# Block-doubling triangular inverse in the delta-rule pair: half-width update products, packed PSUM placement and new semaphore counts

A Trainium2 kernel in raw Bass, reviewed for correctness before it was run.

## The reference

~~~python
import math
import jax, jax.numpy as jnp
from jax import lax
import numpy as np
D_MODEL = 2048
BATCH = 1
SEQ = 256
DEPTH = 1
CONV_DIM = D_MODEL
CONV_WIDTH = 3
GDN_K_HEADS = 16
GDN_V_HEADS = 32
GDN_K_DIM = D_MODEL // GDN_K_HEADS
GDN_V_DIM = D_MODEL // GDN_V_HEADS
GDN_QK_WIDTH = GDN_K_HEADS * GDN_K_DIM
GDN_V_WIDTH = GDN_V_HEADS * GDN_V_DIM
GDN_CONV_WIDTH = 4
GDN_CHUNK = 64
FOX_HEADS = 16
FOX_DIM = D_MODEL // FOX_HEADS
FOX_WIDTH = FOX_HEADS * FOX_DIM
Q_BLOCK = 128
D_FF = 4 * D_MODEL
LN_EPS = 1e-5
NORM_EPS = 1e-6
DEEPNORM_ALPHA = (2 * DEPTH) ** 0.25
DEEPNORM_BETA = (8 * DEPTH) ** -0.25
SPLIT_SIZES = (CONV_DIM, CONV_DIM, CONV_DIM,
               GDN_QK_WIDTH, GDN_QK_WIDTH, GDN_V_WIDTH, GDN_V_WIDTH,
               GDN_V_HEADS, GDN_V_HEADS,
               FOX_WIDTH, FOX_WIDTH, FOX_WIDTH, FOX_HEADS,
               D_MODEL, D_MODEL, D_MODEL)
IN_WIDTH = sum(SPLIT_SIZES)
kernel_name = 'hybrid_conv_gdn_fox_gated_merge_deepnorm_adaln'
def layer_norm(x, g, b):
    xf = x.astype(jnp.float32)
    mu = jnp.mean(xf, axis=-1, keepdims=True)
    var = jnp.mean(jnp.square(xf - mu), axis=-1, keepdims=True)
    return ((xf - mu) * lax.rsqrt(var + LN_EPS) * g + b).astype(x.dtype)
def causal_depthwise_conv(x, w):
    width = w.shape[0]
    seq = x.shape[1]
    xp = jnp.pad(x, ((0, 0), (width - 1, 0), (0, 0)))
    out = xp[:, 0:seq] * w[0]
    for i in range(1, width):
        out = out + xp[:, i:i + seq] * w[i]
    return out
def l2_normalize(t):
    tf = t.astype(jnp.float32)
    return tf * lax.rsqrt(jnp.sum(tf * tf, axis=-1, keepdims=True) + NORM_EPS)
def short_conv_branch(b_gate, c_gate, h, conv_w):
    return b_gate * causal_depthwise_conv(c_gate * h, conv_w)
def chunked_gated_delta_rule(q, k, v, beta, g):
    bsz, seq, heads, dk = q.shape
    dv = v.shape[-1]
    n_chunks = seq // GDN_CHUNK
    def chunks(t):
        t = t.reshape((bsz, n_chunks, GDN_CHUNK, heads) + t.shape[3:])
        return jnp.moveaxis(t, 3, 1)
    q = chunks(q) * (dk ** -0.5)
    k = chunks(k)
    v = chunks(v)
    beta = chunks(beta)
    g = jnp.cumsum(chunks(g), axis=-1)
    tril = jnp.tril(jnp.ones((GDN_CHUNK, GDN_CHUNK), dtype=bool))
    strict = jnp.tril(jnp.ones((GDN_CHUNK, GDN_CHUNK), dtype=bool), k=-1)
    decay = jnp.exp(jnp.where(tril, g[..., :, None] - g[..., None, :], -jnp.inf))
    k_beta = k * beta[..., None]
    lower = jnp.where(strict, jnp.einsum('bhncd,bhnsd->bhncs', k_beta, k) * decay, 0.0)
    eye = jnp.eye(GDN_CHUNK, dtype=lower.dtype)
    rhs = jnp.concatenate([v * beta[..., None], k_beta * jnp.exp(g)[..., None]], axis=-1)
    sol = lax.linalg.triangular_solve(lower + eye, rhs, left_side=True, lower=True, unit_diagonal=True)
    u = sol[..., :dv]
    w = sol[..., dv:]
    intra = jnp.where(tril, jnp.einsum('bhncd,bhnsd->bhncs', q, k) * decay, 0.0)
    q_decay = q * jnp.exp(g)[..., None]
    k_state = k * jnp.exp(g[..., -1:] - g)[..., None]
    chunk_decay = jnp.exp(g[..., -1])
    def step(state, xs):
        u_i, w_i, qd_i, intra_i, ks_i, cd_i = xs
        v_new = u_i - jnp.einsum('bhck,bhkv->bhcv', w_i, state)
        o_i = jnp.einsum('bhck,bhkv->bhcv', qd_i, state) + jnp.einsum('bhcs,bhsv->bhcv', intra_i, v_new)
        state = state * cd_i[..., None, None] + jnp.einsum('bhck,bhcv->bhkv', ks_i, v_new)
        return state, o_i
    xs = tuple(jnp.moveaxis(t, 2, 0) for t in (u, w, q_decay, intra, k_state, chunk_decay))
    state0 = jnp.zeros((bsz, heads, dk, dv), jnp.float32)
    _, o = lax.scan(step, state0, xs)
    return jnp.transpose(o, (1, 0, 3, 2, 4)).reshape(bsz, seq, heads, dv)
def gated_deltanet_branch(q, k, v, z, b_logit, a_logit, conv_w, a_log, dt_bias, norm_w):
    bsz, seq, _ = q.shape
    qkv = jax.nn.silu(causal_depthwise_conv(jnp.concatenate([q, k, v], axis=-1), conv_w))
    q, k, v = jnp.split(qkv, [GDN_QK_WIDTH, 2 * GDN_QK_WIDTH], axis=-1)
    rep = GDN_V_HEADS // GDN_K_HEADS
    q = jnp.repeat(l2_normalize(q.reshape(bsz, seq, GDN_K_HEADS, GDN_K_DIM)), rep, axis=2)
    k = jnp.repeat(l2_normalize(k.reshape(bsz, seq, GDN_K_HEADS, GDN_K_DIM)), rep, axis=2)
    v = v.reshape(bsz, seq, GDN_V_HEADS, GDN_V_DIM).astype(jnp.float32)
    beta = jax.nn.sigmoid(b_logit.astype(jnp.float32))
    g = -jnp.exp(a_log.astype(jnp.float32)) * jax.nn.softplus(a_logit.astype(jnp.float32) + dt_bias.astype(jnp.float32))
    o = chunked_gated_delta_rule(q, k, v, beta, g)
    o = o * lax.rsqrt(jnp.mean(o * o, axis=-1, keepdims=True) + NORM_EPS) * norm_w
    o = o * jax.nn.silu(z.reshape(bsz, seq, GDN_V_HEADS, GDN_V_DIM).astype(jnp.float32))
    return o.reshape(bsz, seq, GDN_V_WIDTH).astype(z.dtype)
def forgetting_attention_branch(q, k, v, f_logit, f_bias):
    bsz, seq, _ = q.shape
    def heads(t):
        return t.reshape(bsz, seq, FOX_HEADS, FOX_DIM).transpose(0, 2, 1, 3)
    q, k, v = heads(q), heads(k), heads(v)
    log_f = jax.nn.log_sigmoid(f_logit.astype(jnp.float32) + f_bias.astype(jnp.float32))
    cum = jnp.cumsum(log_f, axis=1).transpose(0, 2, 1)
    scale = FOX_DIM ** -0.5
    outs = []
    for blk in range(seq // Q_BLOCK):
        q0, q1 = blk * Q_BLOCK, (blk + 1) * Q_BLOCK
        s = jnp.einsum('bhqd,bhkd->bhqk', q[:, :, q0:q1], k[:, :, :q1],
                       preferred_element_type=jnp.float32) * scale
        s = s + cum[:, :, q0:q1, None] - cum[:, :, None, :q1]
        causal = (q0 + jnp.arange(Q_BLOCK))[:, None] >= jnp.arange(q1)[None, :]
        p = jax.nn.softmax(jnp.where(causal, s, -jnp.inf), axis=-1)
        outs.append(jnp.einsum('bhqk,bhkd->bhqd', p.astype(v.dtype), v[:, :, :q1]))
    o = jnp.concatenate(outs, axis=2)
    return o.transpose(0, 2, 1, 3).reshape(bsz, seq, FOX_WIDTH)
def setup_inputs(seed: int = 0) -> dict:
    key = jax.random.key(seed)
    ks = jax.random.split(key, 24)
    f32 = jnp.float32
    def nrm(k, shape, scale):
        return jax.random.normal(k, shape, f32) * scale
    x = nrm(ks[0], (BATCH, SEQ, D_MODEL), 1.0)
    c = nrm(ks[1], (BATCH, D_MODEL), 1.0)
    w_ada = nrm(ks[2], (DEPTH, D_MODEL, 6 * D_MODEL), 0.5 * D_MODEL ** -0.5)
    b_ada = nrm(ks[3], (DEPTH, 6 * D_MODEL), 0.02)
    w_in = nrm(ks[4], (DEPTH, D_MODEL, IN_WIDTH), D_MODEL ** -0.5)
    conv_w = nrm(ks[5], (DEPTH, CONV_WIDTH, CONV_DIM), CONV_WIDTH ** -0.5)
    gdn_conv_w = nrm(ks[6], (DEPTH, GDN_CONV_WIDTH, 2 * GDN_QK_WIDTH + GDN_V_WIDTH), GDN_CONV_WIDTH ** -0.5)
    gdn_a_log = jnp.log(jax.random.uniform(ks[7], (DEPTH, GDN_V_HEADS), f32, 1.0, 16.0))
    dt = jnp.exp(jax.random.uniform(ks[8], (DEPTH, GDN_V_HEADS), f32, math.log(1e-3), math.log(1e-1)))
    gdn_dt_bias = dt + jnp.log(-jnp.expm1(-dt))
    gdn_norm_w = 1.0 + nrm(ks[9], (DEPTH, GDN_V_DIM), 0.02)
    fox_f_bias = jax.random.uniform(ks[10], (DEPTH, FOX_HEADS), f32, 1.0, 4.0)
    w_branch_a = nrm(ks[11], (DEPTH, CONV_DIM, D_MODEL), DEEPNORM_BETA * CONV_DIM ** -0.5)
    w_branch_b = nrm(ks[12], (DEPTH, GDN_V_WIDTH, D_MODEL), DEEPNORM_BETA * GDN_V_WIDTH ** -0.5)
    w_branch_c = nrm(ks[13], (DEPTH, FOX_WIDTH, D_MODEL), DEEPNORM_BETA * FOX_WIDTH ** -0.5)
    w_o = nrm(ks[14], (DEPTH, D_MODEL, D_MODEL), DEEPNORM_BETA * D_MODEL ** -0.5)
    ln1_g = 1.0 + nrm(ks[15], (DEPTH, D_MODEL), 0.02)
    ln1_b = nrm(ks[16], (DEPTH, D_MODEL), 0.02)
    w_ff1 = nrm(ks[17], (DEPTH, D_MODEL, D_FF), D_MODEL ** -0.5)
    w_ff2 = nrm(ks[18], (DEPTH, D_FF, D_MODEL), DEEPNORM_BETA * D_FF ** -0.5)
    ln2_g = 1.0 + nrm(ks[19], (DEPTH, D_MODEL), 0.02)
    ln2_b = nrm(ks[20], (DEPTH, D_MODEL), 0.02)
    return {'x': x, 'c': c, 'w_ada': w_ada, 'b_ada': b_ada, 'w_in': w_in, 'conv_w': conv_w,
            'gdn_conv_w': gdn_conv_w, 'gdn_a_log': gdn_a_log, 'gdn_dt_bias': gdn_dt_bias,
            'gdn_norm_w': gdn_norm_w, 'fox_f_bias': fox_f_bias, 'w_branch_a': w_branch_a,
            'w_branch_b': w_branch_b, 'w_branch_c': w_branch_c, 'w_o': w_o, 'ln1_g': ln1_g,
            'ln1_b': ln1_b, 'w_ff1': w_ff1, 'w_ff2': w_ff2, 'ln2_g': ln2_g, 'ln2_b': ln2_b}
def reference(x, c, w_ada, b_ada, w_in, conv_w, gdn_conv_w, gdn_a_log, gdn_dt_bias, gdn_norm_w,
              fox_f_bias, w_branch_a, w_branch_b, w_branch_c, w_o, ln1_g, ln1_b, w_ff1, w_ff2,
              ln2_g, ln2_b):
    split_points = np.cumsum(SPLIT_SIZES)[:-1].tolist()
    c_act = jax.nn.silu(c)
    for l in range(DEPTH):
        mod = c_act @ w_ada[l] + b_ada[l]
        shift1, scale1, gate1, shift2, scale2, gate2 = jnp.split(mod[:, None, :], 6, axis=-1)
        u = x * (1 + scale1) + shift1
        (cb, cc, ch, gq, gk, gv, gz, gb, ga, fq, fk, fv, ff, ma, mb, mc) = jnp.split(
            u @ w_in[l], split_points, axis=-1)
        y_a = short_conv_branch(cb, cc, ch, conv_w[l])
        y_b = gated_deltanet_branch(gq, gk, gv, gz, gb, ga, gdn_conv_w[l], gdn_a_log[l],
                                    gdn_dt_bias[l], gdn_norm_w[l])
        y_c = forgetting_attention_branch(fq, fk, fv, ff, fox_f_bias[l])
        merged = (jax.nn.sigmoid(ma) * (y_a @ w_branch_a[l])
                  + jax.nn.sigmoid(mb) * (y_b @ w_branch_b[l])
                  + jax.nn.sigmoid(mc) * (y_c @ w_branch_c[l]))
        x = layer_norm(DEEPNORM_ALPHA * x + gate1 * (merged @ w_o[l]), ln1_g[l], ln1_b[l])
        u = x * (1 + scale2) + shift2
        h = jnp.square(jax.nn.relu(u @ w_ff1[l]))
        x = layer_norm(DEEPNORM_ALPHA * x + gate2 * (h @ w_ff2[l]), ln2_g[l], ln2_b[l])
    return x
_drawn_inputs = setup_inputs
def setup_inputs(seed=0):
    import zlib
    import numpy as np
    out = dict(_drawn_inputs(seed))
    spreads = {}
    factors = {'b_ada': 3.296,
     'gdn_a_log': 8.0,
     'gdn_dt_bias': 5.622,
     'gdn_norm_w': 64.0,
     'fox_f_bias': 50.088,
     'ln1_g': 2.731,
     'ln1_b': 2.889,
     'ln2_g': 8.485,
     'ln2_b': 8.362,
     'w_branch_c': 2.789}
    for name, (base, spread) in spreads.items():
        noise = np.random.default_rng([zlib.crc32(name.encode()), seed]).standard_normal(out[name].shape)
        drawn = base * np.exp(spread * noise) if base else spread * noise
        out[name] = __import__('jax').numpy.asarray(drawn.astype(out[name].dtype))
    for name, factor in factors.items():
        out[name] = (out[name] * factor).astype(out[name].dtype)
    return out
~~~

## The kernel before

This version passed the check below.

Parts that the change does not touch are left out, as marked.

~~~python
import concourse.bass as bass
from concourse import mybir
from contextlib import ExitStack
import math
F32 = mybir.dt.float32
F32R = mybir.dt.float32r
ALU = mybir.AluOpType
ACT = mybir.ActivationFunctionType
P = 128
S = 256
MT = S // P
D = 2048
KT = D // P
NC = 512
NCH = D // NC
BPC = NC // P
UK = 2
UPJ = KT // UK
RAWS = 4
PARTS = 4
LEAD = 3
DFF = 4 * D
VH = 32
DV = D // VH
CH = 64
NCK = S // CH
FH = 16
KPC = BPC
VPC = NC // DV
PAIRS = KPC // 2
LEVELS = 5
TAPS_A, TAPS_G = 3, 4
LN_EPS, NORM_EPS = 1e-5, 1e-6
LOG_TERMS = 8
ALPHA = 2.0 ** 0.25
BIG = 1e30
NMOD = 6 * NCH
NMOD_FIRST = 2 * NCH
OFF_CB, OFF_CC, OFF_CH = 0, D, 2 * D
OFF_GQ, OFF_GK, OFF_GV, OFF_GZ = 3 * D, 4 * D, 5 * D, 6 * D
OFF_BA = 7 * D
OFF_FQ = 7 * D + 2 * VH
OFF_FK, OFF_FV, OFF_F = OFF_FQ + D, OFF_FQ + 2 * D, OFF_FQ + 3 * D
OFF_MA = OFF_F + FH
NSM = 2 * VH + FH
MAIN_JOBS = (OFF_GQ, OFF_GK, OFF_GV, OFF_GZ, OFF_FQ, OFF_FK, OFF_FV, OFF_CC, OFF_CH, OFF_CB)
J_GQ, J_GK, J_GV, J_GZ, J_FQ, J_FK, J_FV, J_CC, J_CH, J_CB = range(10)
MAIN_UNITS = len(MAIN_JOBS) * UPJ
MODS = (NMOD - NMOD_FIRST) // NCH
MAIN_RAW = MAIN_UNITS + MODS * UPJ
MOD_START = 17
R_MAIN = NMOD_FIRST * UPJ
R_MERGE = R_MAIN + NCH * MAIN_RAW
R_OUT = R_MERGE + 3 * NCH * 2 * UPJ
R_FF = R_OUT + NCH * UPJ
J_MERGE = NCH * len(MAIN_JOBS)
J_OUT = J_MERGE + 3 * NCH * 2
J_FF = J_OUT + NCH
FFQ = DFF // D
FF_JOBS = 2 * NCH
# ... lines 61 to 100 left out
def layer_program(nc, x, c, w_ada, b_ada, w_in, conv_w, gdn_conv_w, gdn_a_log, gdn_dt_bias,
# ... lines 102 to 104 left out
    with ctx:
        base = (nc.sbuf_base + 31) // 32 * 32
        top = [0]
        def sb(name, shape, dt=F32, at=None):
# ... lines 109 to 112 left out
            assert base + at + size <= nc.sbuf_usable_end, (name, at, size, nc.sbuf_usable_end)
            return nc.alloc_sbuf_tensor_at(name, shape, dt, offset=base + at)
        def flat(t):
            return t[:, :, :].rearrange("p a b -> p (a b)")
        raw = sb("raw", [P, RAWS, UK, NC])
        w_hi = sb("w_hi", [P, PARTS, UK, NC], F32R)
# ... lines 119 to 126 left out
        chunk_upper = sb("chunk_upper", [P, P])
        level_mask = sb("level_mask", [P, LEVELS + 1, P])
        causal_big = sb("causal_big", [P, P])
        mod = sb("mod", [P, 6 * KT])
# ... lines 131 to 151 left out
        QC = sb("QC", [P, BPC, S])
        KC = sb("KC", [P, BPC, S])
        VC = sb("VC", [P, BPC, S])
        FV = VC[:, :, :].rearrange("p (m b) s -> p m (b s)", m=MT)
        SZ = sb("SZ", [P, MT, NC])
        ktok = sb("ktok", [P, MT, NC])
        vtok = sb("vtok", [P, MT, NC])
        FQ = sb("FQ", [P, BPC, S])
        FK = sb("FK", [P, BPC, S])
        X = [dict() for _ in range(2)]
        for e in range(2):
            for n in ("V", "KB", "IT", "L", "B", "T", "TT"):
                X[e][n] = sb(f"{n}{e}", [P, 4, P])
            X[e]["VB"] = X[e]["L"][:, 0:2, :].rearrange("p a (b c) -> p (a b) c", c=DV)
# ... lines 166 to 172 left out
        SC = sb("SC", [P, KPC, 3 * P], at=at0)
        BI = sb("BI", [P, KPC, 3 * P], at=at0 + 4 * KPC * 3 * P)
        PT = sb("PT", [P, KPC, 3 * P], at=at0 + 8 * KPC * 3 * P)
        osq = [X[1]["T"], X[1]["TT"]]
        norm_tmp = [flat(X[e][n]) for n in ("B", "T") for e in range(2)]
        slots_made = []
        x_sb = sb("x_sb", [P, MT, D], at=y_at)
# ... lines 180 to 193 left out
        xr = sb("xr", [P, MT, D], at=y_at + 16384)
        gate_b = sb("gate_b", [P, D], at=y_at + 32768)
        ln_g = sb("ln_g", [P, D], at=y_at + 40960)
        ln_b = sb("ln_b", [P, D], at=tmp_at + 49152)
        stats = sb("stats", [P, MT, NCH, 6], at=tmp_at + 57344)
        aggr = sb("aggr", [P, MT, 2], at=tmp_at + 57344 + 256)
        rstd = sb("rstd", [P, MT], at=tmp_at + 57344 + 288)
        turned2 = stage
        acc = [ctx.enter_context(nc.psum_tensor(f"acc{p}", [P, MT, NC], F32)) for p in range(2)]
        bank = [ctx.enter_context(nc.psum_tensor(f"bank{p}", [P, NC], F32)) for p in range(4)]
        def signal(name, per=1):
            return Signal(ctx.enter_context(nc.semaphore(name)), per)
        raw_ready = [signal(f"raw_ready{s}") for s in range(RAWS)]
        raw_free, hi_ready, lo_ready, units_used = (
            signal(n) for n in ("raw_free", "hi_ready", "lo_ready", "units_used"))
        acc_free = [signal(f"acc_free{p}") for p in range(2)]
        own = {n: ctx.enter_context(nc.semaphore(f"{n}_order")) for n in ("act", "dve", "pool")}
        met = {n: signal(f"{n}_met") for n in ("pe", "act", "dve", "pool")}
        x_in, p_in, ws_in, ln_in, stored, slots_granted = (
            signal(n) for n in ("x_in", "p_in", "ws_in", "ln_in", "stored", "slots_granted"))
        N = {}
        for name, per in dict(
                rows_turned=1, rows_in=1, macc_first=1, mcol_first=1, mod_first=1, x_turned=1, u_made=1,
                u_hi_made=1, u_lo_made=1, small_done=1, small_in=1, small_neg=1, small_exp=1, small_sp=1, logs_made=1,
                sums_done=1, sums_in=1, decay_left=1, ln_var=1, ln_rstd=1, ln_ready=1,
                macc_ready=MODS, mcol_done=MODS, mod_made=MODS,
                turned=3, conv_made=3, silu_made=3, sq_made=1, ssq_done=1, rn_made=1, qk_made=1,
                tok_done=2, k_tok_in=1, v_tok_in=1,
                kk_done=4, gb_done=4, d_made=4, decay_made=4, low_made=4, it_made=4, it_masked=4,
                low_turned=4, l_made=4, b_made=4 * (LEVELS + 1), t1_made=4, t1_turned=4, tt1_made=4,
                v_done=4 * LEVELS, v_made=4 * LEVELS, dtt_done=4 * LEVELS, dt_done=4 * LEVELS,
                tt_made=4 * LEVELS, t_made=4 * LEVELS, kb_made=4, vb_made=4,
                wt_done=4, wt_made=4, u_done=4, uu_made=4,
                ws_done=4 * NCK, qs_done=4 * NCK, vs_made=4 * NCK, o1_made=4 * NCK,
                in_done=4 * NCK, su_done=4 * NCK, s_made=4 * NCK, s_zero=4, o_made=4 * NCK,
                osq_made=MT, rms_in=1, rms_out=1, rms_used=1, yb_tok=MT, yb_turned=1, yb_made=1,
                f_turned=2, f_made=2, fv_made=1, cum_done=1, bias_made=1, scores_done=1, fmax_made=1,
                fexp_made=1, prob_made=1, prob_turned=1, probT_made=1, yc_done=1, yc_made=1,
                c_turned=3, cc_made=1, ch_made=1, conv3_made=1, ya_made=1,
                y_hi=1, y_lo=1, z_turned=1, z_hi_made=1, z_lo_made=1, gate_done=1, gate_made=1,
                x1_turned=1, x1_scaled=1, u2_hi=1, u2_lo=1, squared=NCH, h_turned=NCH, h_hi=NCH,
                h_lo=UPJ).items():
            N[name] = signal(name, per)
        fences = {n: signal(f"{n}_fence", 6) for n in ("pe", "act", "dve", "pool")}
        block = ctx.enter_context(nc.Block())
        w_in_t = w_in[0].rearrange("(k p) n -> p k n", p=P)
        w_ada_t = w_ada[0].rearrange("(k p) n -> p k n", p=P)
        w_br_t = [w[0].rearrange("(k p) n -> p k n", p=P) for w in (w_branch_a, w_branch_b, w_branch_c)]
        w_o_t = w_o[0].rearrange("(k p) n -> p k n", p=P)
        w_ff1_t = w_ff1[0].rearrange("(k p) n -> p k n", p=P)
        w_ff2_t = w_ff2[0].rearrange("(k p) n -> p k n", p=P)
        def meet(eng, me, n, order=None):
            if order is not None:
                order.after()
            eng.sem_inc(met[me].sem, 1)
            for other in met:
                if other != me:
                    eng.wait_ge(met[other].sem, n)
        def fence(eng, me, i, n, order=None):
            if order is not None:
                order.after()
            eng.sem_inc(fences[me].sem, 1)
            for other in fences:
                if other != me:
                    eng.wait_ge(fences[other].sem, fences[other].value(i, n))
        def bank4(b):
            return bank[b][:, :].rearrange("p (a b) -> p a b", a=4)
        def job_wait(eng, j):
            eng.wait_ge(units_used.sem, j * UPJ + (PARTS + UPJ))
        @block.sync
        def _(sp):
            sp.dma_start(rows[0:6 * KT, 0, :], b_ada[0].rearrange("(r p) -> r p", p=P)).then_inc(p_in.sem, 16)
            taps = gdn_conv_w[0].rearrange("w (r p) -> (w r) p", p=P)
            for h in range(2):
                sp.dma_start(rows[0:96, 1 + h, :], taps[96 * h:96 * h + 96, :]).then_inc(p_in.sem, 16)
            sp.dma_start(rows[0:TAPS_A * KT, 3, :], conv_w[0].rearrange("w (r p) -> (w r) p", p=P)).then_inc(p_in.sem, 16)
            sp.dma_start(rows[0:KT, 4, :], c[0].rearrange("(r p) -> r p", p=P)).then_inc(p_in.sem, 16)
            for at, n, src in ((0, VH, gdn_a_log), (VH, VH, gdn_dt_bias), (2 * VH, FH, fox_f_bias)):
                sp.dma_start(gpar[:, at:at + n], src[0].partition_broadcast(P)).then_inc(p_in.sem, 16)
            sp.dma_start(norm_w[:, :], gdn_norm_w[0].partition_broadcast(P)).then_inc(p_in.sem, 16)
            def load(r, rl, src, k0, col):
                if not isinstance(col, int):
                    col = sp.snap(col)
                if not isinstance(k0, int):
                    k0 = sp.snap(k0)
                sp.wait_ge(raw_free.sem, r + 1)
                sp.sem_inc(slots_granted.sem, 1)
                sp.dma_start(raw[:, rl % RAWS, :, :], src[:, bass.ds(k0, UK), bass.ds(col, NC)]
                             ).then_inc(raw_ready[rl % RAWS].sem, 16)
            with sp.Fori(0, NMOD_FIRST) as i:
                for u in range(UPJ):
                    load(i * UPJ + u, u, w_ada_t, UK * u, i * NC)
            sp.dma_start(x_sb[:, :, :], x[0].rearrange("(m p) n -> p m n", p=P)).then_inc(x_in.sem, 16)
            sp.dma_start(ws[:, :, 0:2 * VH], w_in_t[:, :, OFF_BA:OFF_BA + 2 * VH]).then_inc(ws_in.sem, 16)
            sp.dma_start(ws[:, :, 2 * VH:NSM], w_in_t[:, :, OFF_F:OFF_F + FH]).then_inc(ws_in.sem, 16)
            with sp.Fori(0, NCH) as i:
                r = 0
                for u in range(MAIN_UNITS):
# ... lines 292 to 321 left out
        def _(pool):
# ... lines 323 to 339 left out
            for t in (chunk_upper, chunk_ones):
                v = t[:, :].rearrange("p (b c) -> p b c", c=CH)
                keep(v, [[-CH, 2], [0, CH]], 0, 1)
                keep(v, [[CH, 2], [0, CH]], CH - 1, -1)
            keep(chunk_upper[:, :], [[1, P]], 0, -1)
            keep(half_rows[:, 0, :], [[0, P]], CH - 1, -1)
            keep(half_rows[:, 1, :], [[0, P]], -CH, 1)
            keep(causal_big[:, :], [[-1, P]], 0, 1, BIG)
            for l in range(LEVELS + 1):
                s = 1 << l
                v = level_mask[:, l, :].rearrange("p (b h c) -> p b h c", h=2, c=s)[:, :, 0, :]
# ... lines 351 to 358 left out
            with pool.Fori(0, NCH) as i:
# ... lines 360 to 364 left out
                for pair in range(PAIRS):
                    fence(pool, "pool", i, 3 + pair, o)
                    for e in range(2):
                        k = 2 * pair + e
                        xe = X[e]
                        def scale_by(n, width):
                            return cur[:, n, :, 2 * k:2 * k + 2].unsqueeze(3).broadcast_to([P, MT, 2, width])
                        wait("l_made", k + 1)
                        mask = [level_mask[:, l, :].unsqueeze(1).broadcast_to([P, 4, P]) for l in range(LEVELS + 1)]
# ... lines 374 to 383 left out
                    for l in range(LEVELS):
                        for e in range(2):
# ... lines 386 to 389 left out
                            else:
                                wait("v_done", pair * 2 * LEVELS + 2 * (l - 1) + e + 1)
                            o.do(g.tensor_tensor(xe["B"][:, :, :], xe["L"][:, :, :], mask[l + 1], ALU.mult),
                                 N["b_made"], pair * 12 + 2 * (l + 1) + e + 1)
# ... lines 394 to 424 left out
        def _(act):
            o = Order(act, own["act"])
            a = nc.scalar
            def activate(dst, src, func, name=None, k=None, **kw):
                o.do(a.activation(dst, src, func, **kw), N[name] if name else None, k)
            def hi_unit(n, u, r, rl):
# ... lines 431 to 480 left out
            with act.Fori(0, NCH) as i:
# ... lines 482 to 486 left out
                def until(job):
                    while count[0] < (job + 1) * KT:
                        next_slot()
                def take_job(job, dst, func=ACT.Copy):
                    until(job)
                    job_wait(act, i * len(MAIN_JOBS) + job)
# ... lines 493 to 527 left out
                def delta_pair(pair):
# ... lines 529 to 550 left out
                    for l in range(LEVELS):
                        for e in range(2):
                            n = pair * 2 * LEVELS + 2 * l + e + 1
                            wait("v_done", n)
                            activate(flat(X[e]["V"]), bank[e][:, :], ACT.Copy, "v_made", n)
                        next_slot()
# ... lines 557 to 626 left out
            meet(act, "act", 4, o)
            def hi_split(dst, src, name, first):
                for n in range(4):
                    activate(dst[:, 4 * n:4 * n + 4, :], src[:, 4 * n:4 * n + 4, :], ACT.Copy, name, first + n)
# ... lines 631 to 658 left out
            for n in range(8):
                act.wait_ge(N["z_turned"].sem, n + 1)
                activate(z_hi[:, 2 * n:2 * n + 2, :], bank[n % 4][:, :].rearrange("p (a b) -> p a b", a=2), ACT.Copy, "z_hi_made", n + 1)
            def gate_rows(which):
                for n in range(NCH):
                    act.wait_ge(N["gate_done"].sem, which * NCH + n + 1)
                    activate(gate_b[:, n * NC:(n + 1) * NC], bank[n][:, :], ACT.Copy, "gate_made", which * NCH + n + 1)
            gate_rows(0)
            activate(rms[:, 0:1], eps_b[:, 0:1], ACT.Copy)
            o.end()
            with act.Fori(0, NCH // 2) as i:
                count = [0]
                next_slot = slots(i, 2 * UPJ, J_OUT * UPJ, 2 * UPJ, R_OUT, plain_place, count)
                while count[0] < 4 * UPJ:
                    next_slot()
            def ln_scale(which):
                for m in range(MT):
                    act.wait_ge(N["ln_var"].sem, which * MT + m + 1)
                    activate(rstd[:, m:m + 1], aggr[:, m, 1:2], ACT.Ln, bias=eps_b[:, 2:3])
                    o.after()
# ... lines 679 to 728 left out
        def _(dve):
            o = Order(dve, own["dve"])
            v = nc.vector
            def tt(dst, in0, in1, op, name=None, k=None):
                o.do(v.tensor_tensor(dst, in0, in1, op), N[name] if name else None, k)
            def ts(dst, in0, s1, s2, op0, op1=ALU.bypass, name=None, k=None):
                o.do(v.tensor_scalar(dst, in0, s1, s2, op0, op1), N[name] if name else None, k)
            def stt(dst, in0, scalar, in1, op0, op1, name=None, k=None):
                o.do(v.scalar_tensor_tensor(dst, in0, scalar, in1, op0, op1), N[name] if name else None, k)
            def copy(dst, src, name=None, k=None):
                o.do(v.tensor_copy(dst, src), N[name] if name else None, k)
            def lo_unit(n, u, rl):
                dve.wait_ge(hi_ready.sem, n + 1)
                dve.wait_ge(units_used.sem, n + 1)
                v.tensor_tensor(w_lo[:, u % PARTS, :, :], raw[:, rl % RAWS, :, :], w_hi[:, u % PARTS, :, :],
                                ALU.subtract).then_inc(lo_ready.sem, 1)
                dve.wait_ge(lo_ready.sem, n + 1)
                dve.sem_inc(raw_free.sem, 1)
# ... lines 747 to 821 left out
            o.after()
            stt(flat(sm2), flat(sm2), 0.0, flat(sm), ALU.max, ALU.add, "small_sp", 1)
            o.after()
            stt(sm2[:, :, VH:2 * VH], sm2[:, :, VH:2 * VH], -1.0, both(gpar[:, 0:VH]), ALU.mult, ALU.mult)
# ... lines 826 to 828 left out
            dve.wait_ge(N["sums_in"].sem, 1)
            tt(heads[:, 3, :, :], heads[:, 2, :, :], heads[:, 1, :, :], ALU.mult)
            tt(heads[:, 4, :, :], bank[1][:, MT * VH:2 * MT * VH].rearrange("p (m h) -> p m h", m=MT), heads[:, 0, :, :],
               ALU.subtract, "decay_left", 1)
            o.end()
            meet(dve, "dve", 3, o)
            for u in range(LEAD):
                lo_unit(u, u, u)
            with dve.Fori(0, NCH) as i:
# ... lines 838 to 842 left out
                def until(job):
                    while count[0] < (job + 1) * KT:
                        next_slot()
                def taps(dst, srcs, w, ntap, sig_name, sig_k):
                    for n in range(ntap):
                        o.after()
                        for b in range(BPC):
# ... lines 850 to 852 left out
                            if n == 0:
                                ts(dst[:, b, :], srcs(b), w(b, tap), None, ALU.mult, name=args[0], k=args[1])
                            else:
                                stt(dst[:, b, n:S], srcs(b)[:, 0:S - n], w(b, tap), dst[:, b, n:S], ALU.mult, ALU.add, *args)
                def mod_columns(n):
                    wait("mcol_done", n + 1)
                    at = i * (MODS * BPC) + (NMOD_FIRST + n) * BPC
                    tt(mod[:, bass.ds(at, BPC)], bank[0][:, 0:BPC], bada[:, bass.ds(at, BPC)], ALU.add, "mod_made", n + 1)
                def halves(n):
                    return lambda b: bank[n + b // 2][:, (b % 2) * S:(b % 2 + 1) * S]
                fence(dve, "dve", i, 1, o)
                copy(cur[:, :, :, :].rearrange("p a m h -> p (a m) h"),
# ... lines 865 to 883 left out
                for n in range(4):
                    src = (QC, KC)[n // 2][:, 2 * (n % 2):2 * (n % 2) + 2, :].rearrange("p a b -> p (a b)")
                    tt(src, src, norm_tmp[n], ALU.mult, *(("qk_made", 1) if n == 3 else ()))
                next_slot()
                wait("tok_done", 2)
# ... lines 889 to 894 left out
                def delta_pair(pair):
                    fence(dve, "dve", i, 3 + pair, o)
                    next_slot()
                    for e in range(2):
                        k = 2 * pair + e
                        wait("gb_done", k + 1)
                        for q in range(4):
                            t, r = divmod(q, 2)
                            ts(X[e]["V"][:, q, :], bank[2 + e][:, q * P:(q + 1) * P], cur[:, 0, t, 2 * k + r:2 * k + r + 1],
                               0.0, ALU.subtract, ALU.min, *(("d_made", k + 1) if q == 3 else ()))
                    for e in range(2):
                        k = 2 * pair + e
                        wait("kk_done", k + 1)
                        wait("decay_made", k + 1)
                        def over_heads(lo):
                            a = bank[e][:, lo:lo + MT * P].rearrange("p (t c) -> p t c", t=MT)
                            return a.unsqueeze(2).broadcast_to([P, MT, 2, P])
                        four = lambda t: t[:, :, :].rearrange("p (t r) c -> p t r c", r=2)
                        tt(four(X[e]["KB"]), over_heads(0), four(X[e]["V"]), ALU.mult, "low_made", k + 1)
                        tt(four(X[e]["IT"]), over_heads(MT * P), four(X[e]["V"]), ALU.mult, "it_made", k + 1)
                    next_slot()
                    next_slot()
                    for e in range(2):
                        k = 2 * pair + e
                        wait("b_made", pair * 2 * (LEVELS + 1) + e + 1)
                        tt(X[e]["T"][:, :, :], ident[:, :].unsqueeze(1).broadcast_to([P, 4, P]), X[e]["B"][:, :, :],
                           ALU.subtract, "t1_made", k + 1)
                    next_slot()
                    next_slot()
                    for l in range(LEVELS):
                        next_slot()
                        for e in range(2):
                            k = 2 * pair + e
                            n = pair * 2 * LEVELS + 2 * l + e + 1
                            wait("dtt_done", n)
                            if l == 0:
                                wait("tt1_made", k + 1)
                            tt(flat(X[e]["TT"]), flat(X[e]["TT"]), bank[2 if e == 0 else 0][:, :], ALU.subtract, "tt_made", n)
                            wait("dt_done", n)
                            tt(flat(X[e]["T"]), flat(X[e]["T"]), bank[3 if e == 0 else 1][:, :], ALU.subtract, "t_made", n)
                        next_slot()
                    for e in range(2):
                        k = 2 * pair + e
                        wait("u_done", k + 1)
                        copy(X[e]["UU"], bank[2 + e][:, 0:4 * DV].rearrange("p (a b) -> p a b", a=4), "uu_made", k + 1)
                    o.after()
                    next_slot()
                    for j in range(NCK):
                        t, h = divmod(j, 2)
                        rw = slice(CH * h, CH * h + CH)
                        first = pair * 2 * NCK + 2 * j + 1
                        for e in range(2):
                            x_ = X[e]
                            wait("ws_done", first + e)
                            tt(x_["VN"][rw, :], x_["UU"][rw, 2 * t:2 * t + 2, :].rearrange("p a b -> p (a b)"),
                               bank[e][rw, 0:P], ALU.subtract)
                        o.after()
                        for e in range(2):
                            k = 2 * pair + e
                            x_ = X[e]
                            tt(x_["VS"][rw, :].rearrange("p (a b) -> p a b", a=2), x_["VN"][rw, :].rearrange("p (a b) -> p a b", a=2),
                               cur[rw, 4, t, 2 * k:2 * k + 2].unsqueeze(2).broadcast_to([CH, 2, DV]), ALU.mult, "vs_made", first + e)
                        next_slot()
                        for e in range(2):
                            k = 2 * pair + e
                            x_ = X[e]
                            wait("su_done", first + e)
                            for r in range(2):
                                st = x_["ST"][:, r * DV:(r + 1) * DV]
                                stt(st, st, cur_cd[:, j, 2 * k + r:2 * k + r + 1], bank[2 + e][:, 2 * P + r * DV:2 * P + (r + 1) * DV],
                                    ALU.mult, ALU.add, *(("s_made", first + e) if r else ()))
                        for e in range(2):
                            k = 2 * pair + e
                            wait("in_done", first + e)
                            wait("o1_made", first + e)
                            tt(vtok[rw, t, k * P:(k + 1) * P], X[e]["O1"][rw, :], bank[e][rw, P:2 * P], ALU.add, "o_made", first + e)
                        next_slot()
                delta_pair(0)
                for n, job in enumerate((J_FQ, J_FK)):
                    until(job)
                    next_slot()
                    wait("f_turned", n + 1)
                    dst = (FQ, FK)[n]
                    for h in range(2):
                        copy(dst[:, 2 * h:2 * h + 2, :].rearrange("p a b -> p (a b)"), bank[2 * n + h][:, :], *(("f_made", n + 1) if h else ()))
                    if n == 1:
                        mod_columns(1)
# ... lines 982 to 984 left out
                for m in range(MT):
                    wait("osq_made", m + 1)
                    o.do(v.tensor_reduce(rms[:, m * VPC:(m + 1) * VPC], flat(osq[m]).rearrange("p (h d) -> p h d", d=DV),
                                         mybir.AxisListType.X, ALU.add), *((N["rms_in"], 1) if m else ()))
                until(J_FV)
                next_slot()
                wait("rms_out", 1)
                for m in range(MT):
                    o3 = vtok[:, m, :].rearrange("p (h d) -> p h d", d=DV)
                    tt(o3, o3, rms[:, m * VPC:(m + 1) * VPC].unsqueeze(2).broadcast_to([P, VPC, DV]), ALU.mult, *(("rms_used", 1) if m else ()))
                next_slot()
                wait("cum_done", 1)
                for f in range(KPC):
                    ck = bank[2 + f // 2][:, (f % 2) * S:(f % 2 + 1) * S]
                    stt(BI[:, f, 0:P], ck[:, 0:P], cur_f[:, 0, f:f + 1], causal_big[:, :], ALU.subtract, ALU.add)
                    ts(BI[:, f, P:2 * P], ck[:, 0:P], cur_f[:, 1, f:f + 1], None, ALU.subtract)
                    stt(BI[:, f, 2 * P:3 * P], ck[:, P:2 * P], cur_f[:, 1, f:f + 1], causal_big[:, :], ALU.subtract, ALU.add,
                        *(("bias_made", 1) if f == KPC - 1 else ()))
                next_slot()
# ... lines 1004 to 1007 left out
                for f in range(KPC):
                    stt(SC[:, f, :], bank[f][:, 0:3 * P], float(P) ** -0.5, BI[:, f, :], ALU.mult, ALU.subtract)
                o.after()
                for f in range(KPC):
# ... lines 1012 to 1041 left out
                for h in range(2):
                    c2 = FQ[:, 2 * h:2 * h + 2, :].rearrange("p a b -> p (a b)")
                    tt(c2, c2, bank[2 + h][:, :], ALU.mult, *(("ch_made", 1) if h else ()))
                taps(FK, lambda b: FQ[:, b, :], lambda b, tap: cur_cwa[:, tap, b:b + 1], TAPS_A, "conv3_made", 1)
                next_slot()
# ... lines 1047 to 1091 left out
            with dve.Fori(0, NCH // 2) as i:
# ... lines 1093 to 1104 left out
                o.end(NCH // 2)
            def layer_norm(which):
                for m in range(MT):
                    o.after()
# ... lines 1109 to 1112 left out
                for m in range(MT):
                    dve.wait_ge(N["ln_rstd"].sem, which * MT + m + 1)
                    ts(xr[:, m, :], xr[:, m, :], aggr[:, m, 0:1], rstd[:, m:m + 1], ALU.subtract, ALU.mult)
                    o.after()
# ... lines 1117 to 1160 left out
        def _(pe):
            t_ = nc.tensor
            def mm(dst, lhsT, rhs, start=True, stop=True):
                return t_.matmul(dst, lhsT, rhs, start=start, stop=stop)
            def turn(dst, src):
                return t_.transpose(dst, src, ident[:, :])
            def k_tile(n, u, q, dst, j, left):
                k = UK * (u % UPJ) + q
                hi, lo = left
                if q == 0:
                    pe.wait_ge(lo_ready.sem, n + 1)
                if k == 0:
                    pe.wait_ge(acc_free[dst].sem, j)
                sl = u % PARTS
                for m in range(MT):
# ... lines 1176 to 1234 left out
            with pe.Fori(0, NCH) as i:
# ... lines 1236 to 1290 left out
                def delta_pair(pair):
# ... lines 1292 to 1303 left out
                            last = mm(bank[e][:, (MT + t) * P:(MT + t + 1) * P], KC[:, k, ts_], QC[:, k, ts_])
                        last.then_inc(N["kk_done"].sem, 1)
                    next_slot()
                    next_slot()
                    for e in range(2):
                        k = 2 * pair + e
                        wait("low_made", k + 1)
                        wait("it_made", k + 1)
                        for q in range(4):
                            last = turn(bank[e][:, q * P:(q + 1) * P], X[e]["KB"][:, q, :])
                        last.then_inc(N["low_turned"].sem, 1)
                    next_slot()
                    next_slot()
                    for e in range(2):
                        k = 2 * pair + e
                        wait("t1_made", k + 1)
                        for q in range(4):
                            last = turn(bank[2 + e][:, q * P:(q + 1) * P], X[e]["T"][:, q, :])
                        last.then_inc(N["t1_turned"].sem, 1)
                    next_slot()
                    for l in range(LEVELS):
                        for e in range(2):
                            k = 2 * pair + e
                            n = pair * 2 * LEVELS + 2 * l + e + 1
                            x_ = X[e]
                            wait("b_made", pair * 2 * (LEVELS + 1) + 2 * (l + 1) + e + 1)
                            if l == 0:
                                wait("tt1_made", k + 1)
                                wait("l_made", k + 1)
                            else:
                                wait("t_made", pair * 2 * LEVELS + 2 * l)
                            for q in range(4):
                                last = mm(bank[e][:, q * P:(q + 1) * P], x_["B"][:, q, :], x_["TT"][:, q, :])
                            last.then_inc(N["v_done"].sem, 1)
                        next_slot()
                        for e in range(2):
                            n = pair * 2 * LEVELS + 2 * l + e + 1
                            x_ = X[e]
                            wait("v_made", n if e == 0 else n)
                            if e == 1:
                                wait("v_made", n)
                            d1, d2 = (2, 3) if e == 0 else (0, 1)
                            for q in range(4):
                                last = mm(bank[d1][:, q * P:(q + 1) * P], x_["T"][:, q, :], x_["V"][:, q, :])
                            last.then_inc(N["dtt_done"].sem, 1)
                            for q in range(4):
                                last = mm(bank[d2][:, q * P:(q + 1) * P], x_["V"][:, q, :], x_["T"][:, q, :])
                            last.then_inc(N["dt_done"].sem, 1)
                        next_slot()
                    wait("t_made", pair * 2 * LEVELS + 2 * LEVELS)
                    for e in range(2):
                        k = 2 * pair + e
                        x_ = X[e]
                        wait("kb_made", k + 1)
                        for q in range(4):
                            last = mm(bank[e][:, q * P:(q + 1) * P], x_["KB"][:, q, :], x_["TT"][:, q, :])
                        last.then_inc(N["wt_done"].sem, 1)
                        wait("vb_made", k + 1)
                        for q in range(4):
                            last = mm(bank[2 + e][:, q * DV:(q + 1) * DV], x_["TT"][:, q, :], x_["VB"][:, q, :])
                        last.then_inc(N["u_done"].sem, 1)
                    next_slot()
                    for j in range(NCK):
                        t, h = divmod(j, 2)
                        rw = slice(CH * h, CH * h + CH)
                        first = pair * 2 * NCK + 2 * j + 1
                        for e in range(2):
                            k = 2 * pair + e
                            x_ = X[e]
                            if j == 0:
                                wait("wt_made", k + 1)
                                wait("uu_made", k + 1)
                                wait("s_zero", k + 1)
                            else:
                                wait("s_made", first + e - 2)
                                wait("o_made", first + e - 2)
                                wait("o1_made", first + e - 2)
                            for r in range(2):
                                last = mm(bank[e][rw, r * DV:(r + 1) * DV], x_["WT"][:, 2 * t + r, rw], x_["ST"][:, r * DV:(r + 1) * DV])
                            last.then_inc(N["ws_done"].sem, 1)
                            mm(bank[2 + e][rw, P:2 * P], QC[:, k, j * CH:(j + 1) * CH], x_["ST"][:, :]).then_inc(N["qs_done"].sem, 1)
                        next_slot()
                        for e in range(2):
                            k = 2 * pair + e
                            x_ = X[e]
                            wait("vs_made", first + e)
                            wait("o1_made", first + e)
                            if j == 0:
                                wait("it_masked", k + 1)
                            mm(bank[2 + e][:, 2 * P:3 * P], ktok[rw, t, k * P:(k + 1) * P], x_["VS"][rw, :]).then_inc(N["su_done"].sem, 1)
                            for r in range(2):
                                last = mm(bank[e][rw, P + r * DV:P + (r + 1) * DV], x_["IT"][rw, 2 * t + r, rw], x_["VN"][rw, r * DV:(r + 1) * DV])
                            last.then_inc(N["in_done"].sem, 1)
                        next_slot()
# ... lines 1398 to 1479 left out
            for n in range(8):
# ... lines 1481 to 1486 left out
                last.then_inc(N["z_turned"].sem, 1)
            def gate_rows(which, at):
                for n in range(NCH):
                    for b in range(BPC):
# ... lines 1491 to 1535 left out
_INPUTS = ["x", "c", "w_ada", "b_ada", "w_in", "conv_w", "gdn_conv_w", "gdn_a_log", "gdn_dt_bias",
           "gdn_norm_w", "fox_f_bias", "w_branch_a", "w_branch_b", "w_branch_c", "w_o", "ln1_g", "ln1_b",
           "w_ff1", "w_ff2", "ln2_g", "ln2_b"]
def kernel(**inputs):
# ... lines 1540 to 1544 left out
    for name in _INPUTS:
        arrays[f"in_{name}"] = np.ascontiguousarray(inputs[name])
        args.append(nc.dram_tensor(f"in_{name}", arrays[f"in_{name}"].shape, F32, kind="ExternalInput").ap())
    out = nc.dram_tensor("out_dram", (1, S, D), F32, kind="ExternalOutput").ap()
# ... lines 1549 to 1551 left out
~~~

## The change

At each level of the block-doubling inverse, the correction to T is nonzero only in the lower-half columns of each block, and the correction to TT only in the upper-half columns. The change computes and subtracts only those 64 of 128 columns per matrix, and packs both corrections of one head group into one PSUM bank (`bank[2 + e]`). T is not needed after the last level, so its final correction is dropped. The `dt_done` and `t_made` counts shrink to match, and each group now waits on its own predecessor rather than on both groups.

~~~diff
--- before.py
+++ after.py
@@ -220,10 +220,10 @@
                 turned=3, conv_made=3, silu_made=3, sq_made=1, ssq_done=1, rn_made=1, qk_made=1,
                 tok_done=2, k_tok_in=1, v_tok_in=1,
                 kk_done=4, gb_done=4, d_made=4, decay_made=4, low_made=4, it_made=4, it_masked=4,
                 low_turned=4, l_made=4, b_made=4 * (LEVELS + 1), t1_made=4, t1_turned=4, tt1_made=4,
-                v_done=4 * LEVELS, v_made=4 * LEVELS, dtt_done=4 * LEVELS, dt_done=4 * LEVELS,
-                tt_made=4 * LEVELS, t_made=4 * LEVELS, kb_made=4, vb_made=4,
+                v_done=4 * LEVELS, v_made=4 * LEVELS, dtt_done=4 * LEVELS, dt_done=4 * (LEVELS - 1),
+                tt_made=4 * LEVELS, t_made=4 * (LEVELS - 1), kb_made=4, vb_made=4,
                 wt_done=4, wt_made=4, u_done=4, uu_made=4,
                 ws_done=4 * NCK, qs_done=4 * NCK, vs_made=4 * NCK, o1_made=4 * NCK,
                 in_done=4 * NCK, su_done=4 * NCK, s_made=4 * NCK, s_zero=4, o_made=4 * NCK,
                 osq_made=MT, rms_in=1, rms_out=1, rms_used=1, yb_tok=MT, yb_turned=1, yb_made=1,
@@ -257,8 +257,15 @@
                 if other != me:
                     eng.wait_ge(fences[other].sem, fences[other].value(i, n))
         def bank4(b):
             return bank[b][:, :].rearrange("p (a b) -> p a b", a=4)
+        def halves_of(t, l, which):
+            return t[:, :, :].rearrange("p q (b h c) -> p q b h c", h=2, c=2 << l)[:, :, :, which, :]
+        def d_halves(e, which, l):
+            packed = bank[2 + e][:, which * 4 * CH:(which + 1) * 4 * CH]
+            return packed.rearrange("p (q b c) -> p q b c", q=4, c=2 << l)
+        def d_half(e, which, q, l):
+            return d_halves(e, which, l)[:, q]
         def job_wait(eng, j):
             eng.wait_ge(units_used.sem, j * UPJ + (PARTS + UPJ))
         @block.sync
         def _(sp):
@@ -928,11 +935,15 @@
                             n = pair * 2 * LEVELS + 2 * l + e + 1
                             wait("dtt_done", n)
                             if l == 0:
                                 wait("tt1_made", k + 1)
-                            tt(flat(X[e]["TT"]), flat(X[e]["TT"]), bank[2 if e == 0 else 0][:, :], ALU.subtract, "tt_made", n)
-                            wait("dt_done", n)
-                            tt(flat(X[e]["T"]), flat(X[e]["T"]), bank[3 if e == 0 else 1][:, :], ALU.subtract, "t_made", n)
+                            dst = halves_of(X[e]["TT"], l, 1)
+                            tt(dst, dst, d_halves(e, 0, l), ALU.subtract, "tt_made", n)
+                            if l < LEVELS - 1:
+                                n = pair * 2 * (LEVELS - 1) + 2 * l + e + 1
+                                wait("dt_done", n)
+                                dst = halves_of(X[e]["T"], l, 0)
+                                tt(dst, dst, d_halves(e, 1, l), ALU.subtract, "t_made", n)
                         next_slot()
                     for e in range(2):
                         k = 2 * pair + e
                         wait("u_done", k + 1)
@@ -1330,28 +1341,27 @@
                             if l == 0:
                                 wait("tt1_made", k + 1)
                                 wait("l_made", k + 1)
                             else:
-                                wait("t_made", pair * 2 * LEVELS + 2 * l)
+                                wait("t_made", pair * 2 * (LEVELS - 1) + 2 * (l - 1) + e + 1)
+                                wait("tt_made", n - 2)
                             for q in range(4):
                                 last = mm(bank[e][:, q * P:(q + 1) * P], x_["B"][:, q, :], x_["TT"][:, q, :])
                             last.then_inc(N["v_done"].sem, 1)
                         next_slot()
                         for e in range(2):
                             n = pair * 2 * LEVELS + 2 * l + e + 1
                             x_ = X[e]
-                            wait("v_made", n if e == 0 else n)
-                            if e == 1:
-                                wait("v_made", n)
-                            d1, d2 = (2, 3) if e == 0 else (0, 1)
+                            wait("v_made", n)
                             for q in range(4):
-                                last = mm(bank[d1][:, q * P:(q + 1) * P], x_["T"][:, q, :], x_["V"][:, q, :])
+                                last = mm(d_half(e, 0, q, l), x_["T"][:, q, :], halves_of(x_["V"], l, 1)[:, q])
                             last.then_inc(N["dtt_done"].sem, 1)
-                            for q in range(4):
-                                last = mm(bank[d2][:, q * P:(q + 1) * P], x_["V"][:, q, :], x_["T"][:, q, :])
-                            last.then_inc(N["dt_done"].sem, 1)
-                        next_slot()
-                    wait("t_made", pair * 2 * LEVELS + 2 * LEVELS)
+                            if l < LEVELS - 1:
+                                for q in range(4):
+                                    last = mm(d_half(e, 1, q, l), x_["V"][:, q, :], halves_of(x_["T"], l, 0)[:, q])
+                                last.then_inc(N["dt_done"].sem, 1)
+                        next_slot()
+                    wait("tt_made", (pair + 1) * 2 * LEVELS)
                     for e in range(2):
                         k = 2 * pair + e
                         x_ = X[e]
                         wait("kb_made", k + 1)
~~~

## The check

The check is the build for the chip, then a run in the instruction-level simulator with its race detector on. The run must end, and the outputs must be finite and agree with the reference within bounds. The ways it can end:

A. it passes
B. a data race: two accesses to the same memory (SBUF, PSUM or DRAM) that nothing orders, a PSUM bank conflict among them
C. a semaphore race: a wait that different increments can meet, or an increment or clear that is not ordered with a wait and can change what the wait sees
D. deadlock or hang: instructions wait on each other for ever, whether the build finds the cycle, the simulator stops, or the run times out
E. NaN or inf turns up in an output or on the way
F. wrong values: finite, but they differ from the reference by more than the check allows
G. a read of memory that was never written or still holds another tile's data, or an access out of bounds
H. the build refuses the kernel: no space, an operand or instruction that the hardware rules do not allow, or a check of the builder such as low-precision accumulation
I. the chip stops the program with an error

## The review, before the run

**Algebra.** With T the lower inverse, the corrections are T·B·T and its transpose. `level_mask[:, l+1]` keeps column half 0 with block size `2 << l`. T therefore changes only in column half 0, and TT only in column half 1. `halves_of(X[e]["T"], l, 0)` and `halves_of(X[e]["TT"], l, 1)` agree with that. The right-hand operands use the same halves. After the last level only TT is read (`KB`·TT and TT·`VB`), so skipping the last T update is sound in the code shown.

**Shapes.** `halves_of` gives [128, 4, 32>>l, 2<<l]. `d_halves` gives q=4, c=2<<l, b=64/(2<<l)=32>>l, which is equal. Three free dimensions on a DVE `tensor_tensor` already occur in `four(...)`. Each matmul writes 64 contiguous fp32 columns inside one bank.

**Counts.** Each trip makes 2 pairs × 4 levels × 2 groups = 16 increments of `dt_done` and of `t_made`, matching `4 * (LEVELS - 1)`. `dtt_done` and `tt_made` stay at 20.
- At level l≥1 PE waits for `t_made` at `pair*8 + 2(l-1)+e+1` and for `tt_made` at `n - 2`. Both are level l-1 of the same e.
- The final wait, `(pair+1)*10`, is the last `tt_made` of the pair.
- No cyclic wait appears. An omitted user of the old `t_made` numbering cannot be excluded, but none is shown.

**SBUF reuse.** ACT rewrites V after `v_done`, which PE issues after the previous level's T and TT products. DVE writes TT after `dtt_done`, later than PE's read of TT for V. DVE writes T only after `dt_done`, later than both PE reads of T. POOL's B rewrite still waits on `v_done`. These are ordered.

**PSUM reuse across levels.** `bank[e]` is rewritten after PE has waited for `v_made` of the previous level. `bank[2+e]` is rewritten after `tt_made` and `t_made` of the previous level. At level 0, `l_made` and `tt1_made` cover the earlier contents.

**PSUM inside one level: least trusted.** Before, group 0 put dTT in bank 2 and dT in bank 3; group 1 used banks 0 and 1. DVE could read one bank while PE filled the other. Now `bank[2 + e][:, which * 4 * CH:(which + 1) * 4 * CH]` puts dTT in columns 0–255 and dT in columns 256–511 of the same 2 KiB bank.

Take pair 0, l=0, e=0:
1. PE issues four matmuls into bank 2, columns 0–255, and the last raises `dtt_done` to 1.
2. PE goes straight on to four matmuls at `d_half(e, 1, q, l)`, bank 2, columns 256–511, with no wait between.
3. DVE has passed `wait("dtt_done", n)` and runs `tt(dst, dst, d_halves(e, 0, l), ...)`, reading bank 2, columns 0–255.
4. DVE waits for `dt_done` only after that read.

Nothing orders the read in step 3 against the writes in step 2. The same happens with bank 3 for e=1, and at levels 0 to 3: 16 times per trip. Level 4 escapes because it has no dT product.

The bytes are disjoint, but that does not help. The Trainium skill's "PSUM — Partial Sum Buffer" page says two engines on one bank and quadrant collide even at disjoint columns, and the hardware does not arbitrate. All 128 partitions are used, so every quadrant is shared.

The rest of the pair keeps this rule. The state-update matmul into `bank[2 + e][:, 2 * P:3 * P]` first waits for `o1_made`, although O1's data lies in other columns. The new code has no such guard. Either having DVE wait for `dt_done` before its first read or having PE wait for `tt_made` before dT would close it.

**Numerics.** Start flags clear bits over the whole bank, but no product here accumulates, so values would be correct. The dropped columns hold exact zeros. No fresh NaN source appears.

Chances: A 7%, B 86%, C 1%, D 2%, E 0.5%, F 1.5%, G 0.5%, H 1%, I 0.5%.

Forecast: B

## The result

The version failed with a data race.

~~~text
PsumBankConflict: PSUM bank conflict (core 0): DVE READ(bank2) and the earlier PE WRITE(bank2) both use PSUM bank 6, partitions 0-31, and nothing orders them: the earlier instruction is PE instruction #670 and engine DVE is only synchronized with PE instructions through #666. Two engines may not access one 2048-byte PSUM bank within the same 32-partition quadrant at the same time, reads included and whether or not their bytes overlap (here partitions 0-127 on PE and 0-127 on DVE): the bank is one single-ported RAM per partition and the hardware does not arbitrate. On trn2 the NEFF runs to completion and NRT reports TRAINIUM_NC_ERROR_TYPE_PSUM_COLLISION (NRT_EXEC_COMPLETED_WITH_ERR, code 1004), a colliding read can return corrupted data and a colliding Activation or DVE write is mostly dropped; measured for every pairing of a PE write, an Activation read or write and a DVE read or write in one block, clean across quadrants and across banks. Order the two with a semaphore wait, or put them on different banks. (neuron-cc's scheduler fences such pairs, in a pass concourse does not run; Tile serializes the accesses to each PSUM bank.)
Prior Instruction I-8906 :  PE Matmult out=[dt.float32@bank2_set+448:[[512, 128], [1, 64]]] in=[dt.float32@T0_97_set+384:[[512, 128], [4, 32], [1, 2]], dt.float32@V0_92_set+384:[[512, 128], [1, 128]]] start_tensor_calc=True stop_tensor_calc=True tile_size=(128, 128) tile_position=(0, 0)  update:S[dt_done]++1
Current Instruction I-5665 : DVE TensorTensor wait:S[tt1_made]>=R[DVE_tmp_5576] out=[dt.float32@TT0_98_set+2:[[512, 128], [4, 128], [1, 2]]] in=[dt.float32@TT0_98_set+2:[[512, 128], [4, 128], [1, 2]], dt.float32@bank2_set:[[512, 128], [1, 256]]] op=AluOpType.subtract  update:S[tt_made]++1
~~~

## The repair

A later version passed the same check. Against the failing version:

~~~diff
--- before.py
+++ after.py
@@ -215,19 +215,19 @@
         for name, per in dict(
                 rows_turned=1, rows_in=1, macc_first=1, mcol_first=1, mod_first=1, x_turned=1, u_made=1,
                 u_hi_made=1, u_lo_made=1, small_done=1, small_in=1, small_neg=1, small_exp=1, small_sp=1, logs_made=1,
                 sums_done=1, sums_in=1, decay_left=1, ln_var=1, ln_rstd=1, ln_ready=1,
                 macc_ready=MODS, mcol_done=MODS, mod_made=MODS,
                 turned=3, conv_made=3, silu_made=3, sq_made=1, ssq_done=1, rn_made=1, qk_made=1,
                 tok_done=2, k_tok_in=1, v_tok_in=1,
                 kk_done=4, gb_done=4, d_made=4, decay_made=4, low_made=4, it_made=4, it_masked=4,
                 low_turned=4, l_made=4, b_made=4 * (LEVELS + 1), t1_made=4, t1_turned=4, tt1_made=4,
-                v_done=4 * LEVELS, v_made=4 * LEVELS, dtt_done=4 * LEVELS, dt_done=4 * (LEVELS - 1),
+                v_done=4 * LEVELS, v_made=4 * LEVELS, d_done=4 * LEVELS,
                 tt_made=4 * LEVELS, t_made=4 * (LEVELS - 1), kb_made=4, vb_made=4,
                 wt_done=4, wt_made=4, u_done=4, uu_made=4,
                 ws_done=4 * NCK, qs_done=4 * NCK, vs_made=4 * NCK, o1_made=4 * NCK,
                 in_done=4 * NCK, su_done=4 * NCK, s_made=4 * NCK, s_zero=4, o_made=4 * NCK,
                 osq_made=MT, rms_in=1, rms_out=1, rms_used=1, yb_tok=MT, yb_turned=1, yb_made=1,
                 f_turned=2, f_made=2, fv_made=1, cum_done=1, bias_made=1, scores_done=1, fmax_made=1,
                 fexp_made=1, prob_made=1, prob_turned=1, probT_made=1, yc_done=1, yc_made=1,
                 c_turned=3, cc_made=1, ch_made=1, conv3_made=1, ya_made=1,
                 y_hi=1, y_lo=1, z_turned=1, z_hi_made=1, z_lo_made=1, gate_done=1, gate_made=1,
@@ -927,26 +927,25 @@
                         tt(X[e]["T"][:, :, :], ident[:, :].unsqueeze(1).broadcast_to([P, 4, P]), X[e]["B"][:, :, :],
                            ALU.subtract, "t1_made", k + 1)
                     next_slot()
                     next_slot()
                     for l in range(LEVELS):
                         next_slot()
                         for e in range(2):
                             k = 2 * pair + e
                             n = pair * 2 * LEVELS + 2 * l + e + 1
-                            wait("dtt_done", n)
+                            wait("d_done", n)
                             if l == 0:
                                 wait("tt1_made", k + 1)
                             dst = halves_of(X[e]["TT"], l, 1)
                             tt(dst, dst, d_halves(e, 0, l), ALU.subtract, "tt_made", n)
                             if l < LEVELS - 1:
                                 n = pair * 2 * (LEVELS - 1) + 2 * l + e + 1
-                                wait("dt_done", n)
                                 dst = halves_of(X[e]["T"], l, 0)
                                 tt(dst, dst, d_halves(e, 1, l), ALU.subtract, "t_made", n)
                         next_slot()
                     for e in range(2):
                         k = 2 * pair + e
                         wait("u_done", k + 1)
                         copy(X[e]["UU"], bank[2 + e][:, 0:4 * DV].rearrange("p (a b) -> p a b", a=4), "uu_made", k + 1)
                     o.after()
                     next_slot()
@@ -1348,23 +1347,22 @@
                                 last = mm(bank[e][:, q * P:(q + 1) * P], x_["B"][:, q, :], x_["TT"][:, q, :])
                             last.then_inc(N["v_done"].sem, 1)
                         next_slot()
                         for e in range(2):
                             n = pair * 2 * LEVELS + 2 * l + e + 1
                             x_ = X[e]
                             wait("v_made", n)
                             for q in range(4):
                                 last = mm(d_half(e, 0, q, l), x_["T"][:, q, :], halves_of(x_["V"], l, 1)[:, q])
-                            last.then_inc(N["dtt_done"].sem, 1)
                             if l < LEVELS - 1:
                                 for q in range(4):
                                     last = mm(d_half(e, 1, q, l), x_["V"][:, q, :], halves_of(x_["T"], l, 0)[:, q])
-                                last.then_inc(N["dt_done"].sem, 1)
+                            last.then_inc(N["d_done"].sem, 1)
                         next_slot()
                     wait("tt_made", (pair + 1) * 2 * LEVELS)
                     for e in range(2):
                         k = 2 * pair + e
                         x_ = X[e]
                         wait("kb_made", k + 1)
                         for q in range(4):
                             last = mm(bank[e][:, q * P:(q + 1) * P], x_["KB"][:, q, :], x_["TT"][:, q, :])
                         last.then_inc(N["wt_done"].sem, 1)
~~~

## Which parts matter

Each of these was run through the same check:

- only the part of the repair at lines 943 to 943 (from `wait("dt_done", n)`) of the failing version: failed with a data race, as before
- only the part of the repair at lines 1357 to 1357 (from `last.then_inc(N["dtt_done"].sem, 1)`) of the failing version: deadlocked ("DeadlockException: Deadlock detected! / simulate(): machine quiescent with 7 timeline(s) still parked — deadlock: /   core 0 I-2624: parked on SemWait { wait: SyncWait { sync_type: semaphore, id: 170, ant_name: Some("v_done"), wait_mode: sem_ge_reg, wait_value: None, wait_reg: Some("Pool_tmp_2621") }, receive_overhead_ns: 35 }")

## Why

**The fault.** The change put two products that used to have separate banks into one. Group 0 formerly sent the TT correction to bank 2 and the T correction to bank 3, chosen by `d1, d2 = (2, 3) if e == 0 else (0, 1)`. Now `packed = bank[2 + e][:, which * 4 * CH:(which + 1) * 4 * CH]` places them in columns 0–255 and 256–511 of the same bank. The handshake was kept from the two-bank layout.

The order of events for group 0 at level 0:
1. PE writes four matmuls to `d_half(e, 0, q, l)`, and the last raises `dtt_done`.
2. PE runs straight on into four matmuls to `d_half(e, 1, q, l)`, in the same bank. Only the last of these raises `dt_done`.
3. DVE passes `wait("dtt_done", n)` and, at level 0, `wait("tt1_made", k + 1)`. It then reads `d_halves(e, 0, l)`.
4. DVE reaches `wait("dt_done", n)` only after that read.

**How the message fits.**
- The PE output `bank2_set+448` is 256 + 3·64, so it is the q = 3 matmul of the second product.
- Its operand `T0_97_set+384` is 3·128, with pattern `[4, 32], [1, 2]`, so it is half 0 at l = 0.
- DVE writes `TT0_98_set+2`, which is half 1 at l = 0.
- DVE is ordered through PE #666 and the conflict is with #670. The gap of four is the four matmuls after `dtt_done`.
- `acc0` and `acc1` hold two banks each, which makes `bank2` physical bank 6.

**The repair.** It raises one semaphore, `d_done`, on the last matmul into the bank: the T product at levels 0–3 and the TT product at level 4. `wait("d_done", n)` stands before DVE's first read. All of the level's writes to that bank then come before both reads. The next level's writes still come after `tt_made` and `t_made`. This is a cure, and it gives up the overlap of DVE's first subtraction with PE's second product.

The two lines that do the work are the moved `last.then_inc(N["d_done"].sem, 1)` and the DVE wait on it. The new entry in the signal table only supports them. Dropping `wait("dt_done", n)` adds no order: that part alone failed with a data race again. In the repair it has to go, because `dt_done` no longer exists.

Removing `last.then_inc(N["dtt_done"].sem, 1)` alone deadlocked, because its wait remained:
- In DVE's code, `wait("dtt_done", n)` stands before the subtractions that raise `tt_made` and `t_made`, and nothing raises `dtt_done` any more.
- In PE's code, at level 1 the waits on `t_made` and `tt_made` stand before the `v_done` increment.
- In the Pool code, the `v_done` wait stands before the next B is made, so Pool parks there.

The printed park on `v_done` therefore lies downstream of DVE. Only that one of the seven parked timelines is shown.

Keeping both old semaphores and moving `wait("dt_done", n)` above the first subtraction at levels 0–3 would be smaller still (not run).

**Not settled.** The run stops at the first conflict. That the same pattern fails at e = 1 and at levels 1–3 follows from the code, not from the run. The repaired version keeps the half-width products and the reduced `t_made` count, and it passed, so those are not at fault.

## On a chip

Harm is possible on a chip: the Trainium skill's "PSUM — Partial Sum Buffer" page reports that a PE write meeting a VectorE read in one bank and quadrant raises `PSUM_COLLISION`, ends with status 1004 and can return wrong data, even at disjoint columns. Whether DVE's read would really coincide with the four following matmuls in this kernel was not measured. The code only shows that nothing prevents it.

## The review in hindsight

The review was right, and the section "PSUM inside one level" decided it. It set the old bank choice (2 and 3, 0 and 1) beside the new packing. It then followed PE past the `dtt_done` increment and found four more matmuls into the same bank before DVE's next wait. The tool reports just that pair: a write at column 448 of `bank2` against DVE's read of columns 0–255.

It also closed off the tempting excuse that the bytes are disjoint, and pointed to the existing guard with `o1_made` as the rule the kernel follows elsewhere. Its first proposed fix, making DVE wait for `dt_done` before its first read, imposes the same order as the repair at levels 0–3, though it was not run in that form. Its second, making PE wait for `tt_made` before the T product, was not run either.

Its example named pair 0. No real flaw shows.

## What to carry to other kernels

When outputs that had separate PSUM banks are packed into one, redo the handshake per bank: check that each write into that bank is ordered either before the read, by a semaphore the reader waits on, or after it, by a wait of the writer on the reader. Disjoint columns do not separate two engines within one bank and quadrant. When a semaphore is merged or dropped, change its increments and its waits together; here, removing an increment and leaving its wait deadlocked the kernel, and the park shown was on a different semaphore downstream.
